# A change to a kernel

A Trainium2 kernel in raw Bass. Each change is traced through the code before it is run; then its result is given, and at the end why.

## The inputs

From the reference program:

~~~python
D_MODEL = 1024
BATCH = 1
SEQ = 2048
DEPTH = 1
DEC_BATCH = 8
DEC_SEQ = 8
PAST_LEN = 8192
PAGE_SIZE = 128
MIX_DIM = D_MODEL
SSD_D_INNER = MIX_DIM // 2
SSD_HEAD_DIM = 64
SSD_HEADS = SSD_D_INNER // SSD_HEAD_DIM
SSD_GROUPS = 2
SSD_HEADS_PER_GROUP = SSD_HEADS // SSD_GROUPS
D_STATE = 128
CONV_K = 4
CONV_DIM = SSD_D_INNER + 2 * SSD_GROUPS * D_STATE
CHUNK = 128
ATTN_DIM = MIX_DIM - SSD_D_INNER
ATTN_HEAD_DIM = 64
N_HEADS = ATTN_DIM // ATTN_HEAD_DIM
N_KV_HEADS = 2
Q_PER_KV = N_HEADS // N_KV_HEADS
KV_DIM = N_KV_HEADS * ATTN_HEAD_DIM
WINDOW = 128
N_BUCKETS = 32
MAX_EXACT = N_BUCKETS // 2
MAX_DISTANCE = 128
N_MEM = 256
CA_HEADS = 4
CA_HEAD_DIM = 128
CA_DIM = CA_HEADS * CA_HEAD_DIM
D_FF = -(-8 * D_MODEL // (3 * 256)) * 256
IN_DIM = SSD_D_INNER + CONV_DIM + SSD_HEADS + ATTN_DIM + 2 * KV_DIM
EPS = 1e-6
kernel_name = 'hymba_ssd_swa_sink_t5_xattn_step'
~~~

The reference program's inputs, by name, type and shape:

~~~text
x_prompt: float32 [1, 2048, 1024]
x_sample: float32 [8, 8, 1024]
mem_prompt: float32 [1, 256, 1024]
state_conv: float32 [1, 8, 3, 1024]
state_ssm: float32 [1, 8, 8, 64, 128]
cache_swa_k: float32 [1, 8, 128, 2, 64]
cache_swa_v: float32 [1, 8, 128, 2, 64]
cache_mem_k: float32 [1, 8, 256, 4, 128]
cache_mem_v: float32 [1, 8, 256, 4, 128]
rel_bias: float32 [32, 8]
g_mix: float32 [1, 1024]
w_in: float32 [1, 1024, 2312]
conv_w: float32 [1, 4, 1024]
conv_b: float32 [1, 1024]
dt_bias: float32 [1, 8]
a_log: float32 [1, 8]
d_skip: float32 [1, 8]
g_ssd_norm: float32 [1, 512]
sinks: float32 [1, 8]
w_out: float32 [1, 1024, 1024]
g_cross: float32 [1, 1024]
g_mem: float32 [1, 1024]
w_cq: float32 [1, 1024, 512]
w_ck: float32 [1, 1024, 512]
w_cv: float32 [1, 1024, 512]
w_co: float32 [1, 512, 1024]
g_ffn: float32 [1, 1024]
w_gate: float32 [1, 1024, 2816]
w_up: float32 [1, 1024, 2816]
w_down: float32 [1, 2816, 1024]
g_final: float32 [1024]
~~~

## The kernel

This version passes the check below. Parts that the changes do not touch are left out, as marked.

~~~python
from contextlib import ExitStack
from itertools import chain
import concourse.bass as bass
from concourse import mybir
F32 = mybir.dt.float32
F32R = mybir.dt.float32r
I32 = mybir.dt.int32
ALU = mybir.AluOpType
ACT = mybir.ActivationFunctionType
AX_X = mybir.AxisListType.X
P = 128
D = 1024
KT = D // P
SEQ = 2048
TB = 512
NBLK = SEQ // TB
C = TB // P
# ... lines 18 to 59 left out
def panel_order():
    order = [("I", 0, role) for role in FIRST]
    for b in range(NBLK):
        order += [("W", b, n) for n in range(KT)]
        if b + 1 < NBLK:
            order += [("I", b + 1, role) for role in WIN1]
        order += [("Q", b, n) for n in range(CH)]
        if b + 1 < NBLK:
            order += [("I", b + 1, role) for role in WIN2]
        order += [("O", b, n) for n in range(4)]
        if b + 1 < NBLK:
# ... lines 71 to 73 left out
def panel_parts(key, w_in, w_out, w_cq, w_co, w_gate, w_up, w_down):
    def cols(w, c, n=P):
        return w[:, c:c + n].rearrange("(k p) n -> p k n", p=P)
    stage, _, i = key
    if stage == "I":
        role, j = i
        if role == "q":
            return [(P, 0, 64, cols(w_in, COL_Q + 64 * j, 64)),
                    (P, 64, 64, cols(w_in, COL_Q + 256 + 64 * j, 64))], KT, 1
        c0 = {"k": COL_K, "v": COL_V, "x": COL_X, "z": COL_Z}[role] + j * P
        return [(P, 0, P, cols(w_in, c0))], KT, 1
    if stage == "W":
        c = slice(i * P, i * P + P)
# ... lines 87 to 89 left out
    if stage == "Q":
        return [(P, 0, P, cols(w_cq, i * P))], KT, 1
# ... lines 92 to 99 left out
    return [(P, 0, P, cols(w_gate if kind == "gate" else w_up, f * P))], KT, 1
# ... lines 101 to 114 left out
def rsqrt(dve, v, r, t):
    dve.tensor_scalar(r.bitcast(I32), v.bitcast(I32), 1, None, ALU.arith_shift_right)
    dve.drain()
    dve.tensor_scalar(r.bitcast(I32), r.bitcast(I32), -1.0, float(0x5F3759DF), ALU.mult, ALU.add)
    dve.drain()
    for _ in range(3):
        dve.scalar_tensor_tensor(t, r, -0.5, r, ALU.mult, ALU.mult)
        dve.drain()
        dve.tensor_tensor(t, t, v, ALU.mult)
        dve.drain()
        dve.scalar_tensor_tensor(r, t, 1.5, r, ALU.add, ALU.mult)
        dve.drain()
def build(nc, x_prompt, x_sample, mem_prompt, state_conv, state_ssm, cache_swa_k, cache_swa_v,
# ... lines 128 to 144 left out
    pos = {key: n for n, key in enumerate(order)}
# ... lines 146 to 150 left out
    LAST = pos[("F", NBLK - 1, ffn_steps()[0])]
# ... lines 152 to 156 left out
    for n, (parts, _, _) in enumerate(panels):
# ... lines 158 to 164 left out
    for n, (stage, b, i) in enumerate(order):
# ... lines 166 to 184 left out
    for b in range(NBLK):
# ... lines 186 to 192 left out
        use = [t for t in use if t[1] == "r" or b + 1 < NBLK]
        for j, (_, kind, i) in enumerate(use):
            x_tiles.append((kind, b + (kind == "n"), i))
            x_before.append(w0 + 4 if j < XR else min(w0 + use[j - XR][0] + (4 if b == 0 else 6), NPAN))
    x_index = {t: n for n, t in enumerate(x_tiles)}
    def x_uses(n):
        return 16 * (n // XR + 1)
    with ExitStack() as whole:
# ... lines 201 to 214 left out
        small = sb("small", [P, 12, 16])
# ... lines 216 to 337 left out
        rx = held("rx", [P, 3, 16])
        RB = diag[:]
        ssx = rx[:, 0, :]
# ... lines 341 to 451 left out
        with front as (blk, f):
# ... lines 453 to 513 left out
            def _(pool):
# ... lines 515 to 535 left out
                for b2 in range(2):
                    for t in range(TS):
                        rows = slice(b2 * 64 + t, b2 * 64 + t + 57, TS)
# ... lines 539 to 553 left out
            def _(act):
# ... lines 555 to 591 left out
                for j in range(QJ):
                    for v in range(KV):
                        r_ = slice(64 * v, 64 * v + 64)
# ... lines 595 to 661 left out
            def _(dve):
                def token_r(n):
# ... lines 664 to 666 left out
                    rsqrt(dve, nrmS[:, 1:2], nrmS[:, 2:3], nrmS[:, 3:4])
# ... lines 668 to 689 left out
                for bp in range(4):
                    for b2 in range(2):
                        c0 = (2 * bp + b2) * TS
                        rows = slice(64 * b2, 64 * b2 + 64)
# ... lines 694 to 745 left out
                for a in range(2):
                    ps = G[:, 3 + a, 0:2 * (WIN + S)].rearrange("p (c k) -> p c k", c=2)
                    cs2 = slice(2 * a, 2 * a + 2)
# ... lines 749 to 762 left out
                for bb in range(NB):
                    t = slice(bb * TS, bb * TS + TS)
# ... lines 765 to 805 left out
                rsqrt(dve, ssS[:, 1, :], ssS[:, 2, :], ssS[:, 3, :])
# ... lines 807 to 809 left out
                for v in range(KV):
                    r_ = slice(64 * v, 64 * v + 64)
# ... lines 812 to 859 left out
            def _(pe):
# ... lines 861 to 904 left out
                for bb in range(NB):
                    r = slice(64 * (bb % 2), 64 * (bb % 2) + 64)
# ... lines 907 to 959 left out
                for bb in range(NB):
                    r = slice(64 * (bb % 2), 64 * (bb % 2) + 64)
# ... lines 962 to 1023 left out
                for bb in range(NB):
                    r = slice(32 * (bb % 4), 32 * (bb % 4) + 32)
# ... lines 1026 to 1041 left out
                for g in range(2):
                    for b4 in range(4):
                        r = slice(32 * b4, 32 * b4 + 32)
# ... lines 1045 to 1060 left out
                        if h == CH - 1:
                            last.then_inc(f["wc"], 1)
                new_state(4, 6)
                pe.wait_ge(f["so_sb"], 4)
                turn_rows(3)
                new_state(6, NB)
                pe.wait_ge(f["x_sb"], 3)
                state_back(4, NB)
        names = ([f"w_in{r}" for r in range(XRAW)] + [f"xt_in{r}" for r in range(XR)]
                 + ["hi_ready", "lo_ready", "lin_out", "ev_A", "ev_D", "made", "consts",
                    "x0_in0", "x0_in1", "x0_in2", "x0_in3", "bias_in", "mem_in", "ssq", "mem_ok",
                    "slab_in0", "slab_in1", "slab_in2", "slab_in3", "piece", "piece_ev", "turned", "bias_ev", "xT0_out", "km_hi", "km_lo",
                    "x_in0", "x_in1", "x_sq", "x_t", "x_ev", "x_out0", "x_out1", "rx_ready", "r_out",
                    "rb_in", "km_in", "y_out0", "y_out1", "scratch_out",
                    "n1_t", "n1_h", "n1_l", "n2_h", "n2_l", "n3_t", "n3_h", "n3_l",
                    "sq_done", "sqsum_done", "tok", "diag_done", "rb", "rf", "gf", "y_t", "y_ev",
                    "cacc0", "x_silu", "z_silu", "k_hi", "q_hi", "cq_hi", "cq_lo",
                    "xs", "xmax", "xexp", "xprob", "xpt", "xptsb", "xo", "o_hi", "o_lo",
                    "hid_hi", "hid_lo",
                    "dt_p", "dt_sb", "v_t", "v_ev", "dt_t", "dt_r", "dt_e", "dt_u", "dt_l", "da", "rda", "cum", "ex",
                    "xtok", "btok", "diff", "E", "yoff", "xdd", "st", "M", "yd", "y_done", "ysq", "ynorm",
                    "yt", "yt_hi", "yt_lo",
                    "sc", "sc_free", "nmax", "prob", "pn", "pt", "ptsb", "pv_done", "att_hi", "att_lo",
                    "S_in", "S_row_in", "S_g", "S_hid", "S_y", "S_yt", "S_h", "S_sq", "S_out", "tail", "tail_sb", "tail_out"])
        stream = prompt.enter_context(ExitStack())
        s = {n: stream.enter_context(nc.semaphore("m_" + n)) for n in names}
        def x_chunk_in(sp, c):
            if c >= C + 2:
                sp.wait_ge(s["x_t"], c - 1)
                sp.wait_ge(s["x_sq"], c - 1)
            sp.dma_start(xin[:, c % 2, :], x_prompt[0, c * P:c * P + P, :]).then_inc(s[f"x_in{c % 2}"], 16)
        def x_chunk_out(sp, c):
# ... lines 1093 to 1099 stand in the diff
            act.wait_ge(s[f"x0_in{c}"] if c < C else s[f"x_in{c % 2}"], 16 if c < C else 16 * ((c - C) // 2 + 1))
            if c < C:
                src, junk = xin0[:, c, :], T2[:].rearrange("p a n -> p (a n)")
            else:
                if c >= C + 2:
                    act.wait_ge(s[f"x_out{c % 2}"], 16 * ((c - C) // 2))
                src, junk = xin[:, c % 2, :], xout[:, c % 2].rearrange("p i t -> p (i t)")
            act.activation(junk, src, ACT.Square, accum_out=ssx[:, c:c + 1]).then_inc(s["x_sq"], 1)
            act.drain()
            if c >= C:
                act.wait_ge(s["x_t"], c + 1)
                act.activation(xout[:, c % 2], L[:, 0:2, :].rearrange("p a (i t) -> p (a i) t", t=P), ACT.Copy)\
                   .then_inc(s["x_ev"], 1)
        def x_chunk_pe(pe, c):
            if c < C:
                pe.wait_ge(s[f"x0_in{c}"], 16)
                if c >= 2:
                    pe.wait_ge(s["x_ev"], c - 1)
                src, dst = xin0[:, c, :], G[:, 2 * (c % 2):2 * (c % 2) + 2, :]
            else:
                pe.wait_ge(s[f"x_in{c % 2}"], 16 * ((c - C) // 2 + 1))
                pe.wait_ge(s["x_ev"], c)
                src, dst = xin[:, c % 2, :], L[:, 0:2, :]
            for i in range(KT):
                last = pe.transpose(dst[:, i // 4, (i % 4) * P:(i % 4) * P + P], src[:, i * P:i * P + P], ident[:])
            last.then_inc(s["x_t"], 1)
        def x_chunk_dve(dve, c):
            dve.wait_ge(s["x_t"], c + 1)
# ... lines 1128 to 1139 stand in the diff
                  + [("V", h) for h in range(CH)] + [("kt", c) for c in range(2)])
        piece_index = {piece: n for n, piece in enumerate(PIECES)}
# ... lines 1142 to 1149 stand in the diff
                pe.matmul(G[:, 1 + i, :], flip[:], toep[:, 2 * i:2 * i + 2, :], start=True, stop=True)\
                  .then_inc(s["turned"], 1)
        def turn_bias_act(act):
            for i in range(4):
                act.wait_ge(s["turned"], i + 1)
                act.activation(bias[:, 2 * i:2 * i + 2, :], G[:, 1 + i, :].rearrange("p (h k) -> p h k", h=2), ACT.Copy)\
                   .then_inc(s["bias_ev"], 1)
        def piece_pe(pe, e):
            kind, i = e
            n = piece_index[e]
            out = G[:, 5, :]
            if n >= 1:
                pe.wait_ge(s["piece_ev"], n)
            if kind == "mn":
                if i == 0:
                    pe.wait_ge(s["mem_ok"], 2)
                for a in range(2):
                    for c in range(2):
                        last = pe.transpose(out[:, a * NMEM + c * P:a * NMEM + c * P + P],
                                            mem[:, c, (2 * i + a) * P:(2 * i + a) * P + P], ident[:])
            elif kind == "K":
                pe.wait_ge(s[f"slab_in{i}"], 16)
                for k in range(KT):
                    last = pe.matmul(out[:, 0:NMEM], slab[:, i, k, :], mnT[:, k, :], start=(k == 0), stop=(k == KT - 1))
            elif kind == "V":
                pe.wait_ge(s[f"slab_in{i}"], 32)
                for c in range(2):
                    for k in range(KT):
                        last = pe.matmul(out[:, c * P:c * P + P], mnT[:, k, c * P:c * P + P], slab[:, i, k, :],
                                         start=(k == 0), stop=(k == KT - 1))
            else:
                for h in range(CH):
# ... lines 1182 to 1200 left out
        def memory_norm(dve):
            dve.wait_ge(s["ssq"], 2)
            v, r, t = small[:, 1, 0:2], small[:, 2, 0:2], small[:, 3, 0:2]
            dve.tensor_scalar(v, small[:, 0, 0:2], 1.0 / D, EPS, ALU.mult, ALU.add)
            dve.drain()
            rsqrt(dve, v, r, t)
            for c in range(2):
                dve.tensor_scalar(mem[:, c, :], mem[:, c, :], r[:, c:c + 1], None, ALU.mult).then_inc(s["mem_ok"], 1)
        main = nc.Block(no_gpsimd_drain=True)
        with main as blk:
            STEPS = ffn_steps()
            down_index = {step[1:]: d for d, step in enumerate(step for step in STEPS if step[0] == "down")}
            def unit(b, u):
                return (u % 4, u // 4) if b == 0 else (u // 2, u % 2)
            BEATS = {("x", 0): 1, ("q", 2): 2, ("x", 1): 1, ("q", 3): 2, ("z", 0): 2, ("z", 1): 2}
            def n_slot(b, i):
                return i % XR if b == 0 else x_index[("n", b, i)] % XR
            def w_rhs(k):
                return (ym_h[:, k, :], ym_l[:, k, :]) if k < 4 else (q_h[:, k - 4, :], q_l[:, k - 4, :])
            @blk.sync
            def _(sp):
                def load_panel(n):
                    if n >= LAST + XRAW:
                        sp.wait_ge(s["lin_out"], first_out[n - XRAW + 1])
                    elif n >= LAST + RING:
                        sp.wait_ge(s["lo_ready"], LAST)
                    elif RING <= n < LAST:
                        sp.wait_ge(s["lo_ready"], n - RING + 1)
                    for dst, src in panel_dmas(raw_of(n), panels[n][0]):
                        sp.dma_start(dst, src).then_inc(s[f"w_in{raw_place(n)}"], 16)
                def load_x_tile(t):
                    kind, b, i = x_tiles[t]
                    if t >= XR:
                        kind0, b0, i0 = x_tiles[t - XR]
                        if kind0 == "n":
                            sp.wait_ge(s["n1_l"], KT * b0 + i0 + 1)
                        else:
                            sp.wait_ge(s["ev_D"], ev_count[out_of("W", b0, i0)])
# ... lines 1239 to 1245 stand in the diff
                    sp.wait_ge(s["y_ev"], C * b + c + 1)
                    sp.dma_start(y_prompt[0, b * TB + c * P:b * TB + c * P + P, :], yout[:, c % 2, :])\
                      .then_inc(s[f"y_out{c % 2}"], 16)
                def load_slab(w, h):
                    sp.dma_start(slab[:, h], w[:, h * P:h * P + P].rearrange("(k p) n -> p k n", p=P))\
                      .then_inc(s[f"slab_in{h}"], 16)
                def value_slab(h):
                    sp.wait_ge(s["piece"], piece_index[("K", h)] + 1)
                    load_slab(w_cv, h)
                for c in range(C):
                    sp.dma_start(xin0[:, c, :], x_prompt[0, c * P:c * P + P, :]).then_inc(s[f"x0_in{c}"], 16)
                t = 0
                for n in range(NPAN):
                    if n == RING:
                        sp.dma_start(mem[:], mem_prompt[0].rearrange("(c p) d -> p c d", p=P)).then_inc(s["mem_in"], 16)
                        for h in range(CH):
                            load_slab(w_ck, h)
                        sp.dma_start(toep[:], bass.AP(tensor=bias_rows, offset=0,
                                                      ap=[[1, P], [RLEN, HS], [1, 2 * WIN]])).then_inc(s["bias_in"], 16)
                    for b in range(NBLK):
                        w0 = pos[("W", b, 0)]
                        if b == 0 and n == w0 + 4:
                            sp.wait_ge(s["piece"], piece_index[("V", CH - 1)] + 1)
                            x_chunk_in(sp, C)
                            for c in range(C, 4 * NBLK):
# ... lines 1271 to 1278 stand in the diff
                        if n == w0 + (4 if b == 0 else 3):
                            sp.wait_ge(s["att_lo"], 8 * (b + 1))
                            sp.wait_ge(s["ynorm"], b + 1)
                        if 1 <= b < NBLK - 1 and n == pos[("F", b - 1, STEPS[12])]:
                            sp.wait_ge(s["n3_l"], KT * b)
                            load_rb(b + 1)
                        if b >= 1 and n == w0 + 7:
                            store_y(b - 1, 0)
                            store_y(b - 1, 1)
                        if b >= 1 and n == w0 + 9:
                            store_y(b - 1, 2)
                            store_y(b - 1, 3)
                    if n in (10, 11, 12, 13):
                        value_slab(n - 10)
                    if n == 14:
                        sp.wait_ge(s["x_ev"], C)
                        sp.dma_start(xT_dram.ap()[:, :, 0:TB], xT0[:]).then_inc(s["xT0_out"], 16)
                    if n == 15:
                        sp.wait_ge(s["km_lo"], 1)
                        sp.dma_start(kmh_dram.ap(), kmh0[:].bitcast(F32).rearrange("p h m -> p (h m)"))\
                          .then_inc(s["scratch_out"], 16)
                        sp.dma_start(kml_dram.ap(), kml0[:].bitcast(F32).rearrange("p h m -> p (h m)"))\
                          .then_inc(s["scratch_out"], 16)
                    if n == 17:
                        sp.wait_ge(s["piece_ev"], piece_index[("V", CH - 1)] + 1)
                        sp.dma_start(vm_dram.ap(), vm0[:].rearrange("p c n -> p (c n)")).then_inc(s["scratch_out"], 16)
                        sp.dma_start(p_mem_v[0, 0].rearrange("(c p) h d -> p c (h d)", p=P), vm0[:])\
                          .then_inc(s["scratch_out"], 16)
                    if n == 18:
                        sp.wait_ge(s["piece_ev"], len(PIECES))
                        sp.dma_start(p_mem_k[0, 0].rearrange("(c p) h d -> p c (h d)", p=P), kmtok[:])\
                          .then_inc(s["scratch_out"], 16)
                    if n == LAST:
                        sp.wait_ge(s["lin_out"], out_of("W", NBLK - 1, KT - 1) + 1)
# ... lines 1313 to 1328 left out
                for c in range(C):
                    store_y(NBLK - 1, c)
# ... lines 1331 to 1333 left out
                sp.wait_ge(s["y_out0"], 16 * 2 * NBLK)
                sp.wait_ge(s["y_out1"], 16 * 2 * NBLK)
# ... lines 1336 to 1358 left out
            def _(act):
# ... lines 1360 to 1418 left out
                def first_window():
                    over = attention(0)
                    for n, role in enumerate(FIRST):
# ... lines 1422 to 1427 left out
                        beats = BEATS.get(role, 1) if n >= 4 else 0
                        if beats:
                            next(over)
                        for e in AT_SLOT.get(n, []):
# ... lines 1432 to 1516 left out
                                               ACT.Exp, bias=cs_[:, c % 2, 0, h:h + 1],
                                               accum_out=cs_[:, c % 2, 1, h:h + 1]).then_inc(s["xexp"], 1)
                        yield
                        if c >= 1:
                            act.wait_ge(s["xo"], C * b + c)
                            act.activation(cq_h[:, :, (c - 1) * P:c * P],
                                           bank(4).rearrange("p (h t) -> p h t", t=P), ACT.Copy).then_inc(s["o_hi"], 1)
                        yield
                def norm3_hi(b, i):
                    act.wait_ge(s["n3_t"], KT * b + i + 1)
                    act.activation(xa_h[:, i, :], T2[:, i % 2, :], ACT.Copy).then_inc(s["n3_h"], 1)
                def put_y(b, c):
                    act.wait_ge(s["y_t"], C * b + c + 1)
                    if c == 0:
                        act.wait_ge(s["rf"], b + 1)
                    n = 2 * b + c // 2
                    if n >= 1:
                        act.wait_ge(s[f"y_out{c % 2}"], 16 * n)
                    g0 = 2 * (c % 2)
                    act.activation(yout[:, c % 2, :], G[:, g0:g0 + 2, :].rearrange("p a n -> p (a n)"), ACT.Copy,
                                   scale=small[:, 4, c:c + 1]).then_inc(s["y_ev"], 1)
                for c in range(C):
                    x_chunk_act(act, c)
                for n in range(AHEAD):
                    round_panel(n)
                for i in range(KT):
                    norm1_hi(0, i)
                act.wait_ge(s["mem_in"], 16)
                for c in range(2):
                    act.activation(T2[:].rearrange("p a n -> p (a n)"), mem[:, c, :], ACT.Square,
                                   accum_out=small[:, 0, c:c + 1]).then_inc(s["ssq"], 1)
                    act.drain()
                first_window()
# ... lines 1550 to 1557 stand in the diff
                        round_panel(pos[("W", b, n)] + AHEAD)
                        if b == 0:
                            ready, ahead = [n], [n]
                        else:
                            ready = {0: [], 1: [], 2: [0, 1], 3: [2, 3]}.get(n, [n])
                            ahead = {0: [0], 1: [1, 2], 2: []}.get(n, [n])
                            if n in (1, 2):
                                put_y(b - 1, 2 * n - 2)
                                put_y(b - 1, 2 * n - 1)
                        for i in ready:
                            square(b, 0, i, out_of("W", b, i))
                            act.activation(xa_h[:, i, :], hT[:, i, :], ACT.Copy, scale=g_of(PV_CROSS, i))\
                               .then_inc(s["n2_h"], 1)
                        if more:
                            for i in ahead:
                                norm1_hi(b + 1, i)
                    if more:
                        window(b + 1, WIN1)
                    for n in range(CH):
                        round_panel(pos[("Q", b, n)] + AHEAD)
                        act.wait_ge(s["ev_D"], ev_count[out_of("Q", b, n)])
                        if n == 0 and b >= 1:
                            act.wait_ge(s["y_out0"], 32 * b)
                            act.wait_ge(s["y_out1"], 32 * b)
                        act.activation(cq_h[:, n, :], T2[:, n % 2, :], ACT.Copy).then_inc(s["cq_hi"], 1)
                    act.wait_ge(s["lin_out"], out_of("Q", b, CH - 1) + 1)
                    act.dma_start(km_h[:].bitcast(F32), kmh_dram.ap().rearrange("p (h m) -> p h m", h=CH)).then_inc(s["km_in"], 16)
                    act.dma_start(km_l[:].bitcast(F32), kml_dram.ap().rearrange("p (h m) -> p h m", h=CH)).then_inc(s["km_in"], 16)
                    act.dma_start(vm[:], vm_dram.ap().rearrange("p (c n) -> p c n", c=2)).then_inc(s["km_in"], 16)
                    over = cross(b)
                    if more:
                        window(b + 1, WIN2, over)
                    for _ in over:
# ... lines 1591 to 1615 left out
                    for p, step in enumerate(STEPS):
# ... lines 1617 to 1641 left out
                put_y(NBLK - 1, 0)
                put_y(NBLK - 1, 1)
                act.wait_ge(s["S_h"], 1)
                act.activation(youtS[:], hrowS[:], ACT.Square, accum_out=nrmF[:, 0:1]).then_inc(s["S_sq"], 1)
                put_y(NBLK - 1, 2)
                put_y(NBLK - 1, 3)
            @blk.vector
            def _(dve):
# ... lines 1650 to 1675 left out
                def token_rsqrt(b, j):
                    dve.wait_ge(s["tok"], 3 * b + j + 1)
                    v, r, t = small[:, 1, 0:C], small[:, 2, 0:C], small[:, 3, 0:C]
                    dve.tensor_scalar(v, G[:, 5, 0:C], 1.0 / D, EPS, ALU.mult, ALU.add)
                    dve.drain()
                    rsqrt(dve, v, r, t)
# ... lines 1682 to 1690 left out
                def in_slot(b, n, role):
# ... lines 1692 to 1713 left out
                    elif kind == "k":
# ... lines 1715 to 1717 left out
                        if b == NBLK - 1:
# ... lines 1719 to 1733 left out
                def first_window():
                    over = attention(0)
                    for n, role in enumerate(FIRST):
# ... lines 1737 to 1743 left out
                        for _ in range(BEATS.get(role, 1) if n >= 4 else 0):
# ... lines 1745 to 1750 left out
                def ssd(b):
# ... lines 1752 to 1787 left out
                    def decay_factor(c):
                        for out, part in ((rda_h, dah[:].bitcast(F32)), (rda_l, dal[:])):
                            last = dve.tensor_tensor(v3(out[:]), tri_le[:].unsqueeze(1).to_broadcast([P, HS, P]),
                                                     heads(part[:, c * HS:c * HS + HS], P), ALU.mult)
                        last.then_inc(s["rda"], 1)
                    decay_factor(0)
                    yield
                    yield
                    for c in range(C):
                        cc = C * b + c
                        hc = slice(c * HS, c * HS + HS)
                        dve.wait_ge(s["xtok"], cc + 1)
                        if c == 0:
                            dve.wait_ge(s["ex"], b + 1)
                        dve.tensor_tensor(v3(xdt[:]), v3(bank(0)), heads(dt[:, hc], HP), ALU.mult)
                        dve.tensor_tensor(v3(yD[:]), v3(bank(0)), heads(dsk[:], HP), ALU.mult)
                        dve.drain()
                        dve.tensor_tensor(v3(xdd[:]), v3(xdt[:]), heads(ex[:, CHN + c * HS:CHN + c * HS + HS], HP),
                                          ALU.mult).then_inc(s["xdd"], 1)
                        dve.wait_ge(s["btok"], cc + 1)
                        dve.tensor_tensor(cbm[:].rearrange("p (g q) -> p g q", g=2),
                                          bank(1)[:, 256:512].rearrange("p (g q) -> p g q", g=2),
                                          tri_le[:].unsqueeze(1).to_broadcast([P, 2, P]), ALU.mult)
                        dve.drain()
                        for g in range(2):
                            dve.wait_ge(s["E"], 2 * cc + g + 1)
                            part = rda[:, g * 512:g * 512 + 512].rearrange("p (h q) -> p h q", h=4)
                            last = dve.tensor_tensor(part, part, cbm[:, g * P:g * P + P].unsqueeze(1)
                                                     .to_broadcast([P, 4, P]), ALU.mult)
                        last.then_inc(s["M"], 1)
                        yield
                        dve.wait_ge(s["yoff"], cc + 1)
                        dve.tensor_tensor(v3(yac[:]), v3(bank(4)), heads(ex[:, hc], HP), ALU.mult)
                        dve.tensor_tensor(v3(state[:]), v3(state[:]),
                                          heads(ex[:, 2 * CHN + c * HS:2 * CHN + c * HS + HS], HP), ALU.mult)
                        dve.drain()
                        dve.tensor_tensor(yac[:], yac[:], yD[:], ALU.add)
                        dve.wait_ge(s["st"], cc + 1)
# ... lines 1826 to 1838 stand in the diff
                    dve.drain()
                    rsqrt(dve, ssg[:, 1, :], ssg[:, 2, :], ssg[:, 3, :])
                    for c in range(C):
                        for g in range(2):
                            yv = zs[:, 2 * g:2 * g + 2, c * P:c * P + P]
                            last = dve.tensor_scalar(yv, yv, ssg[:, 2, 2 * c + g:2 * c + g + 1], None, ALU.mult)
                    last.then_inc(s["ynorm"], 1)
                    yield
                    for i in range(4):
                        dve.wait_ge(s["yt_hi"], 4 * b + i + 1)
                        dve.scalar_tensor_tensor(ym_l[:, i, :], bank(i), g_of(PV_SSD, i), ym_h[:, i, :].bitcast(F32),
                                                 ALU.mult, ALU.subtract).then_inc(s["yt_lo"], 1)
                        if i % 2 == 1:
                            yield
                def attention(b):
                    vj = lambda t: t.rearrange("p (v j) -> p v j", v=KV)
                    for u in range(9):
                        st = sm[:, u % 3]
                        if u < 8:
                            uu = 8 * b + u
                            c, jp = unit(b, u)
                            hj = slice(2 * jp, 2 * jp + 2)
                            sc = SC[:, u % 2]
                            dve.wait_ge(s["sc"], uu + 1)
                            if u >= 2:
                                dve.wait_ge(s["pt"], uu - 1)
                            dve.tensor_tensor(sc.rearrange("p (v j) k -> p v j k", v=KV),
                                              G[:, 0:2, :].rearrange("p v (j k) -> p v j k", j=2),
                                              bias[:].rearrange("p (v j) k -> p v j k", v=KV)[:, :, hj, :], ALU.add)\
                               .then_inc(s["sc_free"], 1)
                            dve.wait_ge(s["sc_free"], uu + 1)
                            if b == 0 and c == 0:
                                dve.memset(sc[:, :, 0:WIN], NEG)
# ... lines 1872 to 1889 left out
                        if u >= 1:
# ... lines 1891 to 1893 left out
                            cols = slice(c * P, c * P + P)
                            dve.tensor_tensor(q_l[:, 2 * jp:2 * jp + 2, cols],
                                              bank(4)[:, (w % 2) * 256:(w % 2) * 256 + 256]
                                              .rearrange("p (j t) -> p j t", t=P),
                                              q_h[:, 2 * jp:2 * jp + 2, cols].bitcast(F32), ALU.subtract)\
                               .then_inc(s["att_lo"], 1)
                        yield
                def cross(b):
                    yield
                    yield
                    for c in range(C + 1):
                        w = C * b + c
                        if c < C:
                            dve.wait_ge(s["xs"], w + 1)
                            dve.tensor_reduce(cs_[:, c % 2, 0, :], G[:, 0:2, :].rearrange("p a (h m) -> p (a h) m", h=2),
                                              AX_X, ALU.max, negate=True).then_inc(s["xmax"], 1)
                        yield
                        if c < C:
                            dve.wait_ge(s["xexp"], CH * (w + 1))
                            dve.reciprocal(cs_[:, c % 2, 2, :], cs_[:, c % 2, 1, :])
                            dve.drain()
                            dve.tensor_tensor(PC[:, c % 2], PC[:, c % 2],
                                              cs_[:, c % 2, 2, :].unsqueeze(2).to_broadcast([P, CH, NMEM]), ALU.mult)\
                               .then_inc(s["xprob"], 1)
                        if c >= 1:
                            dve.wait_ge(s["o_hi"], w)
                            cols = slice((c - 1) * P, c * P)
                            dve.tensor_tensor(cq_l[:, :, cols], bank(4).rearrange("p (h t) -> p h t", t=P),
                                              cq_h[:, :, cols].bitcast(F32), ALU.subtract).then_inc(s["o_lo"], 1)
                        yield
                def norm3_t(b, i):
                    if i >= 2:
                        dve.wait_ge(s["n3_l"], KT * b + i - 1)
                    dve.scalar_tensor_tensor(T2[:, i % 2, :], hT[:, i, :], g_of(PV_FFN, i), RB, ALU.mult, ALU.mult)\
                       .then_inc(s["n3_t"], 1)
                def norm3_lo(b, i):
                    dve.wait_ge(s["n3_h"], KT * b + i + 1)
                    dve.tensor_tensor(xa_l[:, i, :], T2[:, i % 2, :], xa_h[:, i, :].bitcast(F32), ALU.subtract)\
                       .then_inc(s["n3_l"], 1)
                def final_gain(b, n):
                    dve.wait_ge(s["sq_done"], KT * (3 * b + 2) + n + 1)
                    dve.tensor_scalar(hT[:, n, :], hT[:, n, :], g_of(PV_FINAL, n), None, ALU.mult).then_inc(s["gf"], 1)
                def final_r(b):
                    token_rsqrt(b, 2)
# ... lines 1938 to 1944 stand in the diff
                    norm1_t(0, i)
                    if i >= 1:
                        norm1_lo(0, i - 1)
                norm1_lo(0, KT - 1)
                dve.tensor_copy(wdt16[:, :, 0:HS], wdt[:])
                dve.drain()
                dve.tensor_tensor(wdt16[:, :, HS:2 * HS], wdt[:], wdt16[:, :, 0:HS].bitcast(F32), ALU.subtract)
                dve.tensor_tensor(stack8[:], ident[0:2 * HS, 0:HS], ident[0:2 * HS, HS:2 * HS], ALU.add)
# ... lines 1953 to 1960 stand in the diff
                dve.wait_ge(s["scratch_out"], 80)
                for b in range(NBLK):
                    more = b + 1 < NBLK
                    if b >= 1:
                        final_r(b - 1)
                    for n in range(KT):
                        if b == 0:
                            ready, ahead = [n], [n]
                        else:
                            ready = {0: [], 1: [], 2: [0, 1], 3: [2, 3]}.get(n, [n])
                            ahead = {0: [0], 1: [1, 2], 2: []}.get(n, [n])
                        for i in ready:
                            o = out_of("W", b, i)
                            t = x_index[("r", b, i)]
                            dve.wait_ge(s[f"xt_in{t % XR}"], x_uses(t))
                            dve.wait_ge(s["lin_out"], o + 1)
                            if b >= 1 and i == 0:
                                dve.wait_ge(s["y_t"], C * b)
                            dve.tensor_tensor(hT[:, i, :], bank(bank_of[o]), xt[:, t % XR, :], ALU.add)\
                               .then_inc(s["ev_D"], 1)
                            if i >= 1:
                                sum_squares(b, 0, i - 1)
                        if more:
                            for i in ahead:
                                norm1_t(b + 1, i)
                        for i in ready:
                            dve.wait_ge(s["n2_h"], KT * b + i + 1)
                            dve.scalar_tensor_tensor(xa_l[:, i, :], hT[:, i, :], g_of(PV_CROSS, i),
                                                     xa_h[:, i, :].bitcast(F32), ALU.mult, ALU.subtract)\
                               .then_inc(s["n2_l"], 1)
                        if more:
                            for i in ahead:
# ... lines 1993 to 2048 left out
                    for p, step in enumerate(STEPS):
# ... lines 2050 to 2095 left out
                final_r(NBLK - 1)
# ... lines 2097 to 2099 left out
                rsqrt(dve, nrmF[:, 1:2], nrmF[:, 2:3], nrmF[:, 3:4])
# ... lines 2101 to 2103 left out
            def _(pe):
# ... lines 2105 to 2154 left out
                def ssd(b):
# ... lines 2156 to 2165 left out
                    for i, left in enumerate((tri_le, tri_gt[:].bitcast(F32), ones)):
# ... lines 2167 to 2169 left out
                    for c in range(C):
                        cc = C * b + c
                        t = slice(c * P, c * P + P)
# ... lines 2173 to 2221 left out
                def attention(b):
# ... lines 2223 to 2227 left out
                    for u in range(9):
# ... lines 2229 to 2239 left out
                        if u < 8:
# ... lines 2241 to 2245 left out
                            for jj in range(2):
                                for part in range(3):
                                    for v in range(KV):
                                        r = slice(64 * v, 64 * v + 64)
# ... lines 2250 to 2313 left out
                        last = pe.transpose(G[0:3, 2 if second else 3, i * P:i * P + P], carry[:, j, :], ident[:])
                    last.then_inc(s["tail"], 1)
                    if second:
                        pe.transpose(G[:, 3, 0:P], klast[:], ident[:]).then_inc(s["tail"], 1)
                def turn_y(b, c):
                    pe.wait_ge(s["gf"], KT * (b + 1))
                    if c >= 2:
                        pe.wait_ge(s["y_ev"], C * b + c - 1)
                    for i in range(KT):
                        last = pe.transpose(G[:, 2 * (c % 2) + i // 4, (i % 4) * P:(i % 4) * P + P],
                                            hT[:, i, c * P:c * P + P], ident[:])
                    last.then_inc(s["y_t"], 1)
                for c in range(C):
                    x_chunk_pe(pe, c)
                norm_rows(0, -1)
                pe.wait_ge(s["consts"], 1)
                over = attention(0)
                for n, role in enumerate(FIRST):
                    project(0, role)
                    if n == 2:
                        turn_bias_pe(pe)
                        values(0)
                    beats = BEATS.get(role, 1) if n >= 4 else 0
                    if beats:
                        next(over)
                    for e in AT_SLOT.get(n, []):
                        piece_pe(pe, e)
                    if beats == 2:
                        next(over)
                assert next(over, "done") == "done"
                pe.wait_ge(s["att_lo"], 8)
                pe.wait_ge(s["piece_ev"], len(PIECES))
                dt_project(0)
# ... lines 2347 to 2354 stand in the diff
                    pe.wait_ge(s["yt_lo"], 4 * (b + 1))
                    pe.wait_ge(s["att_lo"], 8 * (b + 1))
                    for n in range(KT):
                        multiply(pos[("W", b, n)], w_rhs)
                        if b >= 1:
                            if n == 0:
                                token_sums(b - 1, 2)
                            elif n in (1, 2):
                                turn_y(b - 1, 2 * n - 2)
                                turn_y(b - 1, 2 * n - 1)
                    if more:
                        project(b + 1, WIN1[0])
                    token_sums(b, 0)
                    for n in range(CH):
                        first = (lambda k: pe.wait_ge(s["n2_l"], KT * b + k + 1)) if n == 0 else None
                        multiply(pos[("Q", b, n)], a_rhs, first)
                        if n == 0:
                            norm_rows(b, 0)
                    over = cross(b)
                    if more:
                        for role in WIN2:
                            project(b + 1, role)
                            next(over, None)
                    for _ in over:
                        pass
                    pe.wait_ge(s["o_lo"], C * (b + 1))
                    for n in range(4):
                        multiply(pos[("O", b, n)], o_rhs)
                    if more:
                        project(b + 1, ("v", 0))
                    token_sums(b, 1)
                    if more:
# ... lines 2387 to 2394 left out
                    for p, step in enumerate(STEPS):
# ... lines 2396 to 2434 left out
                token_sums(NBLK - 1, 2)
                for c in range(C):
                    turn_y(NBLK - 1, c)
# ... lines 2438 to 2463 left out
def kernel(**inputs):
# ... lines 2465 to 2476 left out
    for i, shape in enumerate(_OUTS):
# ... lines 2478 to 2481 left out
~~~

## The check

Each version is built for the chip and then run in the instruction-level simulator with its race detector on. The run must end, and the outputs must be finite and agree with the reference within bounds. A version can fail by a data race, a semaphore race, a deadlock, NaN or inf, wrong values, a read of memory that it has not written, or a refusal by the build. The simulator fills memory that was never written with NaN and refuses most reads of bytes that still belong to an earlier tile.

## Change 1, to the kernel above

~~~diff
--- before.py
+++ after.py
@@ -1093,7 +1093,7 @@
             sp.wait_ge(s["x_ev"], c + 1)
             sp.dma_start(xT_dram.ap()[:, :, c * P:c * P + P], xout[:, c % 2]).then_inc(s[f"x_out{c % 2}"], 16)
         def r_out(sp, g):
-            sp.wait_ge(s["rx_ready"], g)
+            sp.wait_ge(s["rx_ready"], 1)
             sp.dma_start(r_dram.ap()[g * TB:g * TB + TB].rearrange("(c p) -> p c", p=P), rx[:, 0, 4 * g:4 * g + 4],
                          allow_slow_non_contiguous=True).then_inc(s["r_out"], 16)
         def x_chunk_act(act, c):
@@ -1128,12 +1128,12 @@
             dve.tensor_copy(xT0[:, :, c * P:c * P + P],
                             G[:, 2 * (c % 2):2 * (c % 2) + 2, :].rearrange("p a (i t) -> p (a i) t", t=P))\
                .then_inc(s["x_ev"], 1)
-        def r_group(dve, g):
-            dve.wait_ge(s["x_sq"], 4 * g + 4)
-            cols = slice(4 * g, 4 * g + 4)
+        def r_group(dve, g, end):
+            dve.wait_ge(s["x_sq"], 4 * end)
+            cols, w = slice(4 * g, 4 * end), 4 * (end - g)
             dve.tensor_scalar(rx[:, 2, cols], ssx[:, cols], 1.0 / D, EPS, ALU.mult, ALU.add)
             dve.drain()
-            rsqrt(dve, rx[:, 2, cols], rx[:, 1, cols], small[:, 7, 0:4])
+            rsqrt(dve, rx[:, 2, cols], rx[:, 1, cols], small[:, 7, 0:w])
             if g >= 1:
                 dve.tensor_copy(rx[:, 0, cols], rx[:, 1, cols]).then_inc(s["rx_ready"], 1)
         PIECES = ([("mn", i) for i in range(4)] + [("K", h) for h in range(CH)]
@@ -1142,8 +1142,8 @@
         AT_SLOT = {3: PIECES[0:2]}
         for i, piece in enumerate(PIECES[2:]):
             AT_SLOT[4 + i] = [piece]
-        SSD_BEATS = 19
-        CHUNK_AT = {beat: C + i for i, beat in enumerate((0, 1, 2, 4, 5, 7, 8, 10, 11, 13, 14, 16))}
+        PE_CHUNKS = {0: [4], 1: [5], 2: [6], 6: [7, 8], 9: [9, 10], 12: [11, 12], 15: [13, 14, 15]}
+        ACT_CHUNKS = {0: [4], 1: [5], 2: [6], 5: [7, 8], 8: [9, 10], 11: [11, 12], 15: [13, 14, 15]}
         def turn_bias_pe(pe):
             pe.wait_ge(s["bias_in"], 16)
             for i in range(4):
@@ -1239,7 +1239,7 @@
                     sp.dma_start(xt[:, t % XR, :], xT_dram.ap()[:, i, b * TB:b * TB + TB])\
                       .then_inc(s[f"xt_in{t % XR}"], 16)
                 def load_rb(b):
-                    sp.wait_ge(s["r_out"], 16 * b)
+                    sp.wait_ge(s["r_out"], 16 * (NBLK - 1))
                     sp.dma_start(RB, r_dram.ap()[b * TB:b * TB + TB].unsqueeze(0).to_broadcast([P, TB]))\
                       .then_inc(s["rb_in"], 16)
                 def store_y(b, c):
@@ -1271,8 +1271,8 @@
                                 if c + 1 < 4 * NBLK:
                                     x_chunk_in(sp, c + 1)
                                 x_chunk_out(sp, c)
-                                if c % 4 == 3:
-                                    r_out(sp, c // 4)
+                            for g in range(1, NBLK):
+                                r_out(sp, g)
                             sp.wait_ge(s["x_out0"], 16 * (2 * NBLK - 2))
                             sp.wait_ge(s["x_out1"], 16 * (2 * NBLK - 2))
                             load_rb(1)
@@ -1550,8 +1550,8 @@
                 act.wait_ge(s["scratch_out"], 80)
                 dt_rows(0)
                 for beat, _ in enumerate(ssd(0)):
-                    if beat in CHUNK_AT:
-                        x_chunk_act(act, CHUNK_AT[beat])
+                    for c in ACT_CHUNKS.get(beat, []):
+                        x_chunk_act(act, c)
                 for b in range(NBLK):
                     more = b + 1 < NBLK
                     for n in range(KT):
@@ -1826,13 +1826,13 @@
                         dve.tensor_tensor(state[:], state[:], bank(5), ALU.add)
                         yield
                         dve.wait_ge(s["yd"], cc + 1)
-                        if c + 1 < C:
-                            decay_factor(c + 1)
                         dve.drain()
                         dve.tensor_tensor(yac[:], yac[:], bank(0), ALU.add)
                         dve.drain()
                         dve.tensor_tensor(zs[:, :, c * P:c * P + P], yac[:].rearrange("p (i n) -> p i n", n=P),
                                           bank(1).rearrange("p (i n) -> p i n", n=P), ALU.mult).then_inc(s["y_done"], 1)
+                        if c + 1 < C:
+                            decay_factor(c + 1)
                         yield
                     dve.wait_ge(s["ysq"], 8 * (b + 1))
                     dve.tensor_scalar(ssg[:, 1, :], ssg[:, 0, :], 1.0 / 256, EPS, ALU.mult, ALU.add)
@@ -1938,7 +1938,7 @@
                     dve.tensor_copy(small[:, 4, 0:C], small[:, 2, 0:C]).then_inc(s["rf"], 1)
                 for c in range(C):
                     x_chunk_dve(dve, c)
-                r_group(dve, 0)
+                r_group(dve, 0, 1)
                 diagonal(rx[:, 1, 0:C])
                 row_back(0, -1)
                 for i in range(KT):
@@ -1953,8 +1953,8 @@
                 dve.wait_ge(s["consts"], 1)
                 first_window()
                 for beat, _ in enumerate(ssd(0)):
-                    if CHUNK_AT.get(beat, 0) % 4 == 3:
-                        r_group(dve, CHUNK_AT[beat] // 4)
+                    if beat == 16:
+                        r_group(dve, 1, NBLK)
                 dve.wait_ge(s["xT0_out"], 16)
                 dve.wait_ge(s["x_out0"], 16 * (2 * NBLK - 2))
                 dve.wait_ge(s["x_out1"], 16 * (2 * NBLK - 2))
@@ -2347,8 +2347,8 @@
                 for beat, _ in enumerate(ssd(0)):
                     if beat == 0:
                         pe.wait_ge(s["ev_A"], ev_count[out_of("I", 0, FIRST[-1])])
-                    if beat in CHUNK_AT:
-                        x_chunk_pe(pe, CHUNK_AT[beat])
+                    for c in PE_CHUNKS.get(beat, []):
+                        x_chunk_pe(pe, c)
                 pe.wait_ge(s["x_ev"], 4 * NBLK)
                 for b in range(NBLK):
                     more = b + 1 < NBLK
~~~

### Trace

1. The hunks, in order.
- `r_out`: its wait becomes `rx_ready >= 1`.
- `r_group(dve, g, end)`: one call over columns 4g to 4·end of `rx`, with scratch `small[:, 7, 0:w]`.
- `SSD_BEATS` and `CHUNK_AT` give way to `PE_CHUNKS` and `ACT_CHUNKS`.
- `load_rb`: waits `r_out >= 16 * (NBLK - 1)` = 48.
- Sync: the three `r_out` calls move behind the whole chunk loop.
- ACT loop: chunks from `ACT_CHUNKS`.
- DVE `ssd`: `decay_factor(c + 1)` moves behind the `y_done` multiply.
- DVE: `r_group(dve, 0, 1)`, later `r_group(dve, 1, NBLK)` at beat 16.
- PE loop: chunks from `PE_CHUNKS`.

2. `r_out` and `rx_ready`. The only increment stands under `if g >= 1:`, on the `tensor_copy` into `rx[:, 0, cols]`. `r_group(dve, 0, 1)` skips it; `r_group(dve, 1, 4)` gives exactly one, after columns 4 to 15 are copied. `r_out` for g = 1, 2, 3 reads columns 4–7, 8–11, 12–15, all covered by that one copy. The value 1 therefore means all twelve columns are ready.

3. `r_group` shapes. For (0, 1): wait `x_sq >= 4`, columns 0:4, w = 4. For (1, 4): wait 16, columns 4:16, w = 12. `rx` is [P, 3, 16] and `small` is [P, 12, 16], so 12 columns fit. The operands in `rsqrt` all have width 12. Is `small[:, 7, 4:12]` in use elsewhere? Printed uses touch rows 0 to 4 and row 7; other uses would be in left-out lines.

4. Does the copy overwrite sums still needed? `ssx = rx[:, 0, :]` is the destination. `x_sq` rises once per `x_chunk_act`, for c = 0..15, so 16 means every square has completed, and columns 4 to 15 have been consumed by the first `tensor_scalar`. Drains stand after that op and after each step of `rsqrt`, the last included, so the copy reads finished values. The Trainium skill says on the Vector engine that drain-like gaps do not protect same-engine reads unless waited; here explicit `drain()` instructions stand between the dependent ops.

5. `r_out` semaphore. Three DMAs raise it to 16·3 = 48. `load_rb(1)`, `load_rb(2)` and `load_rb(3)` all wait for 48, the full total. The DMA page of the Trainium skill warns that DMAs in flight sharing one semaphore can fill each other's partial counts; a wait for the whole sum cannot be met early. The later loads pass at once, and `RB` itself is still guarded by `n3_l`.

6. Chunk coverage. PE: 4, 5, 6, then 7–8, 9–10, 11–12, 13–15, so 4..15 in order. ACT has the same lists at beats 0, 1, 2, 5, 8, 11, 15. Both give twelve chunks, in ascending order. DVE's beats: with the old `SSD_BEATS = 19`, the chunk part has 12 yields, then 1 after `ynorm` and 2 in the `yt` loop, leaving 4 in front. So chunk c's yields are 4+3c, 5+3c, 6+3c, and beat 16 falls behind `ynorm`; all beats used exist.

7. First pair, chunks 7 and 8. SP: in(7) needs `x_t >= 6`, `x_sq >= 6`; in(8) needs 7 and 7, met once chunk 6 is done. PE chunk 7: `x_in1 >= 32`, `x_ev >= 7`. ACT chunk 7: `x_out1 >= 16`, the store of chunk 5; it squares, then waits `x_t >= 8`, evacuates, `x_ev` = 8. PE chunk 8 waits `x_ev >= 8` and `x_in0 >= 48` (loads 4, 6, 8). ACT chunk 8 waits `x_out0 >= 32` (stores of 4 and 6). Every one is earlier work.

8. Last triple, 13 to 15. SP in(15) needs `x_t >= 14`, `x_sq >= 14`, that is chunk 13 finished, inside the same beat on both engines. SP has by then issued in(14) and out(13): out(13) waits `x_ev >= 14`. ACT chunk 15 waits `x_out1 >= 80`: stores of 5, 7, 9, 11, 13. SP reaches each without `rx_ready`, as `r_out` now stands behind the loop. Had it stayed inside, SP would have waited at c = 7 for a DVE call at beat 16; the move removes that loop.

9. Can the offset beats lock? ACT holds behind its segment 5 until PE has run segment 6; PE then holds for chunk 8 until ACT evacuates 7. The question is whether PE's segment 6 needs something from ACT's segment 6 or later. PE's and ACT's `ssd` bodies are left out. From DVE: segment 4 waits `E` of chunk 0 and segment 7 that of chunk 1; segments 5 and 6 wait only `yoff`, `st`, `yd`. So in printed lines DVE asks nothing of `E` between 4 and 7, and PE's `yd` depends on `M`, which DVE raises in segment 4. The other pairs, 8/9 and 11/12, sit three beats later with the same phase. Nothing printed forms a cycle.

10. The triple at beat 15 and DVE's `ysq >= 8`. DVE waits for it in segment 16; PE and ACT exchange chunks using only SP and each other. DVE then raises `ynorm`, and `r_group` waits for `x_sq` = 16. SP waits for `rx_ready` after all stores. No chunk of the triple waits for DVE.

11. PSUM. Chunks use `L[:, 0:2, :]`. PE's `x_ev >= c` holds each rewrite until the previous copy; the first is held by the `ev_A` wait at beat 0. `pe.wait_ge(s["x_ev"], 4 * NBLK)` precedes the W panels. DVE's `ssd` lines name banks 0, 1, 4, 5; two chunks in one beat add no overlap.

12. `decay_factor(c + 1)`. It writes `rda_h` and `rda_l` behind the same `yd >= cc + 1` wait as before, and no wait lies between its old and new places, only two drains and two ops. `rda` therefore still arrives in the same segment, so nothing is lost to a waiter; a PE write released by `rda` now follows the reads of `bank(0)` and `bank(1)`, which is stricter. For yac, the drain before `yac + bank(0)` stays behind the earlier add, and the drain before the multiply stays. At c = 3 the call is skipped, as before.

13. Remaining names: `CHUNK_AT` disappears from all three printed loops, and both printed `r_group` calls have the new argument. SP's hold at panel w0+4 lasts until DVE's beat 16, the same beat at which the old group 3 ran.

14. Weighing: the riskiest part is ACT running one beat ahead of PE at 5/6, 8/9 and 11/12, with the bodies unprinted; the printed `x_t`, `x_ev`, `x_in` and `x_out` waits form no cycle. The riskiest new access, the store of columns 4–15 by `r_out`, is closed by the single `rx_ready` increment on the copy of all twelve. A pass is forecast, with a deadlock as the remaining risk.

Verdict before the run: it passes the check (chance of passing: 85 in 100).

### Result

The version passed the check. It also gave the right result on a Trainium2 chip.

## Why change 1 passed

A near version failed with a semaphore race:

~~~text
SemaphoreRace: SP (I-1512) waits for semaphore $211 m_r_out >= 16, which can be met by SP (I-1504) (incremented it to 16) and also by SP (I-1508) (incremented it to 48): on hardware the wait may pass after either.
~~~

From that version to this one:

~~~diff
--- before.py
+++ after.py
@@ -1240,5 +1240,5 @@
                       .then_inc(s[f"xt_in{t % XR}"], 16)
                 def load_rb(b):
-                    sp.wait_ge(s["r_out"], 16 * b)
+                    sp.wait_ge(s["r_out"], 16 * (NBLK - 1))
                     sp.dma_start(RB, r_dram.ap()[b * TB:b * TB + TB].unsqueeze(0).to_broadcast([P, TB]))\
                       .then_inc(s["rb_in"], 16)
~~~

The change issues the three `r_out` stores back to back behind the chunk loop, all gated by the same `rx_ready >= 1`. That is safe because `r_group(dve, 1, NBLK)` raises `rx_ready` once, on the copy of columns 4 to 15.

The easiest place to break is `m_r_out`. No wait now stands between the stores' completions, so a partial count does not name a store. In the near version `load_rb(1)` waited for 16. The message says that wait could be met by I-1504 (to 16) or I-1508 (to 48). These are likely the first and a later `r_out`. The load could then read its row of `r_dram` before that row had landed. `sp.wait_ge(s["r_out"], 16 * (NBLK - 1))` asks for 48, the sum of all three. The Trainium skill's page on DMA gives the rule: DMAs in flight that share a semaphore can fill each other's counts.

The earlier kernel also waited `16 * b`. Likely its stores were spaced. ACT's chunk 11 waits `x_out1 >= 48`, which includes the store of chunk 9, issued after `r_out(1)`. Only then can `x_sq` reach 12, `rx_ready` reach 2 and `r_out(2)` start. This chain orders when `r_out(2)` is issued. It also puts its increments after those of `r_out(1)`: by the DMA page an SDMA engine's increment lands only after that engine's earlier writes, and the store of chunk 9, over 128 partitions like `r_out(1)`, was issued behind it on the same queue.

The trace in hindsight. The forecast was right. Step 5 decided it: 3 stores of 16 make 48, so the wait for 48 cannot be met early.

Step 11 is false in "DVE's `ssd` lines name banks 0, 1, 4, 5": the `yt` loop also reads `bank(i)` for i = 0 to 3, so banks 0 to 5 are named. The step's chunk ordering through `x_ev` does not depend on that list.

Step 9 rested on the left-out `ssd` bodies of PE and ACT, and step 3 on left-out uses of `small`. The run found no deadlock from the offset beats and no fault over the scratch. Step 8's lock, had `r_out` stayed in the loop, was not run.

To carry over. When DMAs that share a semaphore are moved together so that nothing waits between them, check that each wait on it asks for the full total of those issued, not for one DMA's share, unless something else already orders the waiter after the DMA it counts.
